# A change to a kernel

A Trainium2 kernel in raw Bass. Each change is traced through the code before it is run; then its result is given, and at the end why.

## The inputs

From the reference program:

~~~python
D_MODEL = 1024
BATCH = 1
SEQ = 256
DEPTH = 2
GRID_W = 64
CTX_LEN = 256
QBLK = 128
ROPE_THETA = 10000.0
EPS = 1e-6
NEG = -1e30
DH = 64
N_BRANCH = 4
BR_WIDTH = 8 * DH
H_A = 8
Q_LORA = 256
KV_LORA = 128
NOPE_A = 64
ROPE_A = 32
V_A = 64
H_B = 8
KV_B = 2
WINDOW = 128
H_C = 8
KH_MAX = 8
KW = 16
H_D = 8
KV_D = 2
D_FF = 256 * (-(-8 * D_MODEL // (3 * 256)))
MOD_CHUNKS = 6
IN_SPLITS = (
    ('a_cq', Q_LORA), ('a_ckv', KV_LORA), ('a_kr', ROPE_A),
    ('b_q', H_B * DH), ('b_k', KV_B * DH), ('b_v', KV_B * DH),
    ('c_q', H_C * DH), ('c_k', H_C * DH), ('c_v', H_C * DH),
    ('d_q', H_D * DH), ('d_k', KV_D * DH), ('d_v', KV_D * DH),
    ('gate', N_BRANCH * D_MODEL),
)
IN_COLS = sum(w for _, w in IN_SPLITS)
kernel_name = 'hybrid_gated_mixer_dit'
_drawn_inputs = setup_inputs
def setup_inputs(seed: int = 0) -> dict:
    key = jax.random.key(seed)
    ks = jax.random.split(key, 23)
    f32 = jnp.float32
    def nrm(k, shape, std):
        return jax.random.normal(k, shape, f32) * std
    def gain(k, n):
        return 1.0 + 0.05 * jax.random.normal(k, (DEPTH, n), f32)
    L = DEPTH
    return {
        'x': nrm(ks[0], (BATCH, SEQ, D_MODEL), 1.0),
        'c': nrm(ks[1], (BATCH, D_MODEL), 1.0),
        'ctx': nrm(ks[2], (BATCH, CTX_LEN, D_MODEL), 1.0),
        'c_ctx': nrm(ks[3], (D_MODEL,), 1.0),
        'w_mod': nrm(ks[4], (L, D_MODEL, MOD_CHUNKS * D_MODEL), 0.5 * D_MODEL ** -0.5),
        'b_mod': nrm(ks[5], (L, MOD_CHUNKS * D_MODEL), 0.02),
        'g_pre_mix': gain(ks[6], D_MODEL),
        'g_post_mix': gain(ks[7], D_MODEL),
        'g_pre_ffn': gain(ks[8], D_MODEL),
        'g_post_ffn': gain(ks[9], D_MODEL),
        'w_in': nrm(ks[10], (L, D_MODEL, IN_COLS), D_MODEL ** -0.5),
        'g_a_q': gain(ks[11], Q_LORA),
        'g_a_kv': gain(ks[12], KV_LORA),
        'w_a_uq': nrm(ks[13], (L, Q_LORA, H_A * (NOPE_A + ROPE_A)), Q_LORA ** -0.5),
        'w_a_ukv': nrm(ks[14], (L, KV_LORA, H_A * (NOPE_A + V_A)), KV_LORA ** -0.5),
        'sink_b': nrm(ks[15], (L, H_B), 0.5),
        'rpb_c': nrm(ks[16], (L, H_C, 2 * KH_MAX - 1, 2 * KW - 1), 0.2),
        'g_d_q': gain(ks[17], DH),
        'g_d_k': gain(ks[18], DH),
        'w_branch': nrm(ks[19], (L, N_BRANCH, BR_WIDTH, D_MODEL), BR_WIDTH ** -0.5),
        'w_out': nrm(ks[20], (L, D_MODEL, D_MODEL), D_MODEL ** -0.5),
        'w_ffn_in': nrm(ks[21], (L, D_MODEL, 2 * D_FF), D_MODEL ** -0.5),
        'w_ffn_out': nrm(ks[22], (L, D_FF, D_MODEL), D_FF ** -0.5),
    }
def setup_inputs(seed=0):
    import zlib
    import numpy as np
    out = dict(_drawn_inputs(seed))
    spreads = {}
    factors = {'g_pre_mix': 3.043,
     'g_post_ffn': 2.845,
     'g_a_q': 8.0,
     'g_a_kv': 4.893,
     'sink_b': 64.0,
     'rpb_c': 6.678,
     'g_d_q': 8.0,
     'g_d_k': 8.0}
    for name, (base, spread) in spreads.items():
        noise = np.random.default_rng([zlib.crc32(name.encode()), seed]).standard_normal(out[name].shape)
        drawn = base * np.exp(spread * noise) if base else spread * noise
        out[name] = jnp.asarray(drawn.astype(out[name].dtype))
    for name, factor in factors.items():
        out[name] = (out[name] * factor).astype(out[name].dtype)
    return out
~~~

## The kernel

This version passes the check below. Parts that the changes do not touch are left out, as marked.

~~~python
from contextlib import ExitStack
import math
import numpy as np
import concourse.bass as bass
from concourse import mybir
ALU = mybir.AluOpType
ACT = mybir.ActivationFunctionType
F32 = mybir.dt.float32
F32R = mybir.dt.float32r
AX_X = mybir.AxisListType.X
P = 128
DEPTH, D, SEQ, CTX, DFF, DH = 2, 1024, 256, 256, 2816, 64
NTOK = SEQ + CTX
KT = D // P
GRID = 64
# ... lines 16 to 20 left out
WIDTHS = (('a_cq', QL), ('a_ckv', KVL), ('a_kr', ROPE), ('b_q', 512), ('b_k', 128), ('b_v', 128),
          ('c_q', 512), ('c_k', 512), ('c_v', 512), ('d_q', 512), ('d_k', 128), ('d_v', 128), ('gate', 4 * D))
OFF = {}
for _n, _w in WIDTHS:
    OFF[_n] = sum(w for _, w in WIDTHS[:len(OFF)])
FT = DFF // P
PIECE = 512
W_RING = 5
L_RING = 4
EX_AFTER = 2000
DEN_AFTER = 5000
PV_AFTER = 5000
MOD_RATE = (0.2, 0.8, 1.6, 0.9)
MOD_COST = {'modw': (0, 0.96, 1.93), 'modsum': (0, 0.3, 0.3)}
# ... lines 35 to 42 stand in the diff
AHEAD = 4
MOD_COLS = 256
MOD0 = 16 * P
MOD0_DVE = 6 * P
MOD0_ROWS = ((5, MOD0_DVE, 512), (6, MOD0_DVE + 512, 512), (7, MOD0_DVE + 1024, 256))
ROWS = 85
CONST = {}
for _n, _w in (('ident', 128), ('ones', 1), ('power', 8), ('rotB', 128), ('rotA', 128), ('cosB', 256), ('sinB', 256),
# ... lines 51 to 53 left out
NFIRST, NKEPT, NCONST = CONST['power'][1], CONST['halves'][1], CONST['maskB'][1]
O_HI, O_LO, Q_AT, K_AT, V_AT, PT_AT = 0, 8192, 16384, 18432, 20480, 22528
ARENA = PT_AT + 4096
M_HI, M_LO = Q_AT, Q_AT + KT * NTOK
SUMS_AT = M_LO + KT * NTOK
H_HI, H_LO = 0, FT * NTOK
CQ_HI, CQ_LO, CKV_HI, CKV_LO = O_HI + 6144, O_HI + 7168, O_LO + 6144, O_LO + 6656
BIAS_AT = (O_HI + 4096, O_LO + 4096)
BIAS = 4 * 384
QUARTER = 4 * NTOK
# ... lines 64 to 70 stand in the diff
    'mod0': ('mod0_dve', 'mod0_pe'), 'mod0row': ('mod0_row_act', 'mod0_row_dve'), 'mod0sum': ('mod0_sum',), 'init': (),
    'modw': ('mod_first', 'mod_acc'), 'modsum': ('mod_sum',), 'modadd': ('mod_ready',), 'coef': ('coef_ready',),
    'xsq': ('x_squares',), 'ysq': ('ysq_done',), 'zsq': ('zsq_done',), 'hz': ('hz_done',),
    'yadd': ('y_added',), 'zadd': ('z_added',), 'hadd': ('h_added',), 'sums': ('first_sums',), 'sums_rest': ('sums_done',),
    'wide': ('stat_wide',), 'moment': ('moment_part', 'moment_part', 'moment_part', 'moment_part', 'moment_ready'),
    'pow': ('stat_rstd',), 'gmm': ('piece_used',), 'mstat': ('stat_mean', 'stat_rstd'),
    'stat': ('stat_sum', 'stat_mean', 'stat_rstd', 'stat_wide'),
    'bcast': ('rstd_bcast',), 'apS': ('ap_scaled',), 'apA': ('ap_full', 'ap_hi'), 'apB': ('ap_lo',),
    'post': ('post_scaled', 'h_new'),
    'evac': ('raw_ready',), 'evacsq': ('rawsq_ready',), 'gn': ('normed',), 'rot': ('rotated',),
    'rope': ('rope_sin', 'rope_cos', 'roped'), 'qks': ('op_hi', 'op_lo'), 'vtr': ('v_turned',), 'vs': ('v_hi', 'v_lo'),
    'tab': (), 'bias': ('bias_full', 'bias_hi', 'bias_lo'),
    'sc': ('scores',), 'sc2': ('scores',), 'second': ('scores',), 'mx': ('max_ready', 'negmax_ready'), 'ex': ('exp_done',),
    'sinksum': ('sum_ready',), 'den': ('rec_ready', 'prob_ready'),
    'tr': ('p_turned',), 'trs': ('pt_hi', 'pt_lo'), 'pv': ('pv_done',), 'ov': ('o_hi', 'o_lo'),
    'gsig': ('gate_tanh',), 'gmul': ('gate_mul',), 'gacc': ('gate_acc',), 'ms': ('m_hi', 'm_lo'),
    'yev': ('y_ready',), 'fsig': ('ffn_sig', 'ffn_silu'), 'fh': ('ffn_h', 'hid_hi', 'hid_lo'),
    'tout': ('out_turned', 'out_copied'),
}
class ModPlan:
    def __init__(self, p):
        self.p, self.owed, self.todo, self.per = p, 0.0, [], MOD_COLS // P
        self.fresh, self.free_after, self.layer, self.late = 0, None, 0, []
# ... lines 94 to 96 left out
    def enter(self, layer, free_after):
        self.layer, self.owed = layer, 0.0
        self.fresh, self.free_after = RINGS['mod1' if layer else 'mod'], free_after
    def rest(self, l):
        while self.late or self.todo and self.todo[0][1][0] <= l:
            self.some(1) if l == 0 else self.point(2)
        self.p.mods_done.append([key for kind, key, _ in self.p.steps if kind == 'modw'][-1])
    def weigh(self, key, j, sides):
        p, ring = self.p, 'mod1' if key[0] else 'mod'
# ... lines 106 to 117 left out
    def some(self, rate):
        first = True
        self.owed += rate
        while self.todo and self.todo[0][1][0] == self.layer and self.owed >= 1:
# ... lines 122 to 126 left out
            first = False
# ... lines 128 to 133 left out
        self.late = [(key, left - 1) for key, left in self.late]
# ... lines 135 to 148 left out
class Plan:
    def __init__(self):
        self.steps, self.tile = [], {}
        self.slot, self.freed, self.users = {}, {}, {r: [] for r in RINGS}
# ... lines 153 to 157 left out
        self.made.update((name, key) for name in SIGNALS[kind])
# ... lines 159 to 164 left out
        self.slot[ring, key] = len(users) % n
        self.freed[ring, key] = users[-n] if len(users) >= n else ()
        users.append(frees)
    def gemm(self, key, pieces, src, kt_of, rows, n, frees, need=(), ring='acc'):
        self.take(ring, key, *frees)
        self.tile[key] = dict(pieces=pieces, src=src, kt=kt_of, rows=rows, n=n, need=need, ring=ring)
        out = []
        for j, _ in enumerate(pieces):
            out.append(('mm', (key, j), {}))
        return out
# ... lines 175 to 184 left out
def build_plan():
    p = Plan()
    S = p.steps
# ... lines 188 to 194 left out
        for k, ring, frees, c0, cols, n in members:
            p.take(ring, k, *frees)
            p.tile[k] = dict(group=key, ring=ring, rows=cols, n=n)
    def apply(nm, l, which, n, first, posts=None):
# ... lines 199 to 258 left out
    for l in range(DEPTH):
        last = l == DEPTH - 1
        nq = SEQ if last else NTOK
        ckv, kr, cq = (l, 'ckv'), (l, 'kr'), [(l, 'cq', 0), (l, 'cq', 1)]
        nm, first = (l, 'pre_mix'), ('first', l, 'mix')
# ... lines 264 to 273 left out
        def proj(name, key, n, c0=0, cols=P, halves=None, frees=(), need=None):
# ... lines 275 to 278 left out
        kgen, items, of_unit, first_head = {}, [], [], {}
# ... lines 280 to 291 left out
        def piece_cost(n, kts=4):
            return 3 * kts * n
        TURN = 4 * 256
        def pieces_then(make, cost, count=2):
            steps = []
            def first():
# ... lines 298 to 300 left out
        def chain(key, kind, n, make, ring, gen, free, rows=P, g=None):
# ... lines 302 to 331 left out
        def v_chain(key, gen, free, wide, make=None):
# ... lines 333 to 339 left out
            def store():
                p.take('V', gen, free)
                p.step('vs', key, wide=wide, dst=gen)
            if make:
                out += pieces_then(make, piece_cost(NTOK))
            return out + [(0, evac), (TURN, turn), (0, store)]
        def projection(u):
            _, b, j = u
# ... lines 348 to 351 left out
            if b == 'A':
                key, qkey = (l, 'A', 'kv', j), (l, 'A', 'q', j)
                def kv():
                    S.extend(p.gemm(key, [dict(w='ukv', l=l, h=j)], 'ckv', lambda _: range(1), P, NTOK,
                                    [('op_lo', key), ('raw_ready', key)], {0: [('op_lo', ckv)]}))
                def kstore():
                    p.take('K', gen, kfree)
                    p.step('qks', key, src='acc', rows=(0, NOPE), n=NTOK, dst=('K', gen))
                qs = chain(qkey, 'A', nq, lambda: p.gemm(
                    qkey, [dict(w='uq', l=l, h=j)], 'cq', lambda _: range(2), DA, nq, [('raw_ready', qkey)],
                    {0: [('op_lo', cq[1]), ('op_lo', cq[0])]}), 'Q', u, qfree, rows=DA)
                vs = v_chain(key, gen, vfree, DH)
                return [*qs[:3], (piece_cost(NTOK, 1), kv), vs[0], qs[3], (0, kstore), vs[1], qs[4], vs[2]]
# ... lines 365 to 367 left out
            done = 'op_lo' if b == 'C' else 'rawsq_ready' if b == 'D' else 'raw_ready'
            qkey, nkey, vkey = ((l, b, x, j) for x in 'qkv')
            qs = chain(qkey, b, nq, lambda: proj(low + '_q', qkey, nq, c0=j * P, halves=halves,
                                                 frees=[(done, qkey)]), 'Q', u, qfree, g=(l, 83))
            if gen != u and j:
                return qs
            ks = chain(nkey, b, NTOK, lambda: proj(low + '_k', nkey, NTOK, c0=own, frees=[(done, nkey)]),
                       'K', gen, kfree, g=(l, 84))
# ... lines 376 to 389 stand in the diff
            p.step('bias', (u, i), l=l)
        def table(u, i):
            p.take('tab', (u, i), ('bias_full', (u, i)))
            p.step('tab', (u, i))
        def emit(item_no):
            k = item_no
            if 2 <= k < len(items) + 2:
                it2 = items[k - 2]
                g = it2[:3]
                if it2[3] == 0:
                    p.take('PT', g, ('pv_done', g))
# ... lines 401 to 403 left out
            if k < len(items):
                it = items[k]
                if it[0][1] == 'A':
                    p.take('S', it, ('exp_done', it))
                    p.step('sc', it)
                elif it[1] == first_head[it[0]]:
                    other = items[k + 1]
                    p.take('S', it, ('exp_done', it))
                    p.take('S', other, ('exp_done', other))
# ... lines 413 to 416 left out
                p.take('small', it, ('prob_ready', it))
                p.step('mx', it)
        def emit_den(k):
            if k < len(items):
                if items[k][0][1] == 'B':
                    p.step('sinksum', items[k])
                p.step('den', items[k])
        def emit_pv(k):
            if 2 <= k < len(items) + 2 and (items[k - 2][2] == 'c' or items[k - 2][3] == 1):
                g = items[k - 2][:3]
                p.take('pv', g, ('o_lo', g))
                p.step('pv', g)
                p.step('ov', g)
        per = len(items) // 4
        def gate(dt, n):
            k = (l, dt, n)
            steps = []
            def first():
# ... lines 435 to 446 stand in the diff
            end = items[(n + 1) * per - 1][:3]
            steps = []
            def first():
                steps.extend(halved(p.gemm(('up', k), [dict(w='w_branch', l=l, b=n, row=0, nk=4, cols=P, starts=[dt * P])],
                                           'O', lambda _: range(4 * n, 4 * n + 4), P, nq, [('gate_mul', k)],
                                           {0: [('o_lo', end)]})))
                S.append(steps.pop(0))
            def mul():
                if n:
                    p.take('fil', ('gate', k), ('gate_acc', k))
                p.step('gmul', k, n=nq)
                if n:
                    p.step('gacc', k, n=nq)
            return [(piece_cost(nq) / 2, first, 'acc'), (piece_cost(nq) / 2, lambda: S.append(steps.pop(0)), None), (0, mul, None)]
        class Filler:
            def __init__(self):
                self.todo, self.late, self.open = [], [], False
            def flush(self):
                while self.late:
                    self.late.pop(0)()
            def ready(self, owed):
                if not self.todo or owed < self.todo[0][0] / 2:
                    return False
                ring = self.todo[0][2]
                if ring and not p.ready(ring):
                    self.flush()
                return not ring or p.ready(ring)
            def half(self):
                return bool(self.todo) and self.open
            def piece(self):
                cost, make, _ = self.todo.pop(0)
                make()
                self.open = not self.open
                self.flush()
                while self.todo and not self.todo[0][0]:
                    self.late.append(self.todo.pop(0)[1])
                return cost
            def rest(self):
                while self.todo:
                    self.ready(math.inf)
                    self.piece()
                self.flush()
        fill = Filler()
        def base_cost(k):
            c = 0
            if k < len(items):
                both = items[k][0][1] != 'A'
                if not both or items[k][1] == first_head[items[k][0]]:
                    c += 3 * NTOK if items[k][2] == 'x' else 6 * CTX
            if 2 <= k < len(items) + 2:
                c += TURN
                if items[k - 2][2] == 'c' or items[k - 2][3] == 1:
# ... lines 499 to 509 stand in the diff
            lo, hi = 0, sum(forced) + work
            for _ in range(60):
                mid = (lo + hi) / 2
                lo, hi = (mid, hi) if sum(max(0, mid - f) for f in forced) < work else (lo, mid)
            return [max(0, lo - f) for f in forced]
        def run_slot(k, micro, owed):
            emit(k)
            spent, ex, den, pv, turn = 0, k >= len(items), False, False, 0
            if l == 0:
                mods.some(MOD_RATE[min(k // per, 3)])
            micro = list(micro)
            while micro or fill.ready(owed):
                more = fill.ready(owed) or fill.half()
                if micro and (not micro[0][0] or not more or turn == 0):
                    cost, make = micro.pop(0)
                    make()
                    if cost:
                        fill.flush()
                        turn = 1
                else:
                    cost, turn = fill.piece(), 0
                    owed -= cost
                spent += cost
                if not ex and spent >= EX_AFTER:
                    p.step('ex', items[k])
                    ex = True
                if ex and not den and spent >= DEN_AFTER:
                    emit_den(k)
                    den = True
                if ex and not pv and spent >= PV_AFTER:
                    emit_pv(k)
                    pv = True
            if not ex:
                p.step('ex', items[k])
            if not den:
                emit_den(k)
            if not pv:
                emit_pv(k)
            fill.flush()
            for make in kept.get(k, ()):
                make()
            return owed
        p.kgen.update(kgen)
        fill.todo = [step for dt in range(AT_START[l]) for step in gate(dt, 0)]
# ... lines 554 to 561 left out
        def latent_rstd(nm, n):
            p.take('acc', ('bc', nm), ('normed', nm))
            p.step('bcast', nm, n=n)
        def latent_store(k, nm, n, col, dst):
            p.step('gn', k, bc=nm, n=n, g=(l, col))
            p.step('qks', k, src='raw', rows=(0, P), n=n, dst=dst)
        def gate_piece():
            fill.piece()
            fill.piece()
        latent(ckv, NTOK)
        p.take('rawk', kr, ('op_hi', kr), ('op_lo', kr))
        p.step('evac', kr, rows=(0, DA), n=NTOK)
        latent_sum(ckv, [ckv], KVL, NTOK)
        latent(cq[0], nq)
        gate_piece()
        latent_rstd(ckv, NTOK)
        latent(cq[1], nq)
        latent_sum(cq[1], cq, QL, nq)
        latent_store(ckv, ckv, NTOK, 82, ('ckv', 0))
        gate_piece()
        latent_rstd(cq[1], nq)
        p.take('acc', ('rot', kr), ('rope_sin', kr))
        p.step('rot', kr, rows=DA, t='A', normed=False)
        fill.flush()
        gate_piece()
        if l:
            gate_piece()
            fill.flush()
        for t, k in enumerate(cq):
            latent_store(k, cq[1], nq, 80 + t, ('cq', t))
        p.take('tmp', ('rope', kr), ('roped', kr))
        p.step('rope', kr, rows=DA, t='A')
        p.step('qks', kr, src='raw', rows=(NOPE, DA), n=NTOK, dst=('kr', 0))
# ... lines 595 to 597 left out
        fill.flush()
        for cost, micro in projection((l, 'A', 0)):
            if cost == TURN:
                gate_piece()
            micro()
        fill.rest()
        n_slots = len(items) + 3
        micros, kept, bias_at, table_at = [[] for _ in range(n_slots)], {}, {}, {}
        at_item = 0
        for un, mine in enumerate(of_unit):
            if un + 1 < len(units):
                u2 = (l, *units[un + 1][:2])
# ... lines 610 to 616 stand in the diff
                        table_at[at_item + len(mine) - 4 + i] = (u2, i)
            at_item += len(mine)
        forced = [base_cost(k) + sum(c for c, _ in micros[k]) for k in range(n_slots)]
        for n in range(4):
            a, b = n * per + 3 if n else 0, (n + 1) * per + 3
            gates = [gate(dt, of) for of, d0, d1 in GATES[l][n] for dt in range(d0, d1)]
            ups = [up(dt, n - 1) for dt in range(KT)] if n else []
            for i, steps in enumerate(ups):
                fill.todo += steps
                if i:
                    for g in gates[(i - 1) * len(gates) // (KT - 1):i * len(gates) // (KT - 1)]:
                        fill.todo += g
            if not n:
                fill.todo += [step for steps in gates for step in steps]
            quota, owed = levels(forced[a:b], sum(c for c, _, _ in fill.todo)), 0
            for k in range(a, b):
# ... lines 633 to 636 left out
                owed = run_slot(k, micros[k], owed + quota[k - a])
            fill.rest()
        if l == 0:
            mods.rest(0)
        for dt in range(KT):
            for _, stage, _ in up(dt, 3):
                stage()
            if dt:
                p.step('ms', (l, dt - 1), n=nq)
# ... lines 646 to 655 stand in the diff
                if dt == KT - 2 and which == 1 and not ends:
                    mods.rest(l + 1)
                    for g in range(3):
                        p.step('coef', (l + 1, g))
                p.step('yev', key, n=nq, l=l, which=which)
                for what in whats:
                    if 0 < dt < KT - 1:
                        p.take('tmp' if what == 'hz' else 'fil', (what, key), (what[0] + '_added', key))
                    elif dt == KT - 1:
                        p.take('tmp' if what != 'ysq' else 'fil', (what, key), ('first_sums' if what == 'ysq' else 'sums_done', nmo))
                    p.step(what, key, n=nq)
                for what in whats if 0 < dt < KT - 1 else ():
                    p.step(what[0] + 'add', key, n=nq)
        nmo = (l, 'post_mix')
        output(nmo, l, 0, lambda dt: [dict(w='w_out', l=l, row=4 * j, nk=4, cols=P, starts=[dt * P]) for j in range(2)],
               'M', lambda j: range(4 * j, 4 * j + 4), {j: [('m_lo', (l, 4 * j + 3))] for j in range(2)})
        nm2, first = (l, 'pre_ffn'), ('first', l, 'ffn')
        ks = [(l, f) for f in range(2)]
        group(first, [(('fa', ks[0]), 'acc', [('ffn_silu', ks[0])], 0, P, nq), (('fa', ks[1]), 'acc', [('ffn_silu', ks[1])], P, P, nq),
                      (('fb', ks[0]), 'spare', [('ffn_h', ks[0])], 2 * P, P, nq),
                      (('fb', ks[1]), 'merge', [('ffn_h', ks[1])], 3 * P, P, nq)],
              [dict(w='w_ffn_in', l=l, row=kt, nk=1, cols=4 * P, starts=[0, DFF]) for kt in range(KT)],
              nm2)
        turnover(nmo, nm2, l, 1, nq, first)
        if not last:
            mods.enter(1, ('sums', 'first_sums', nmo))
        def sigmoid(k):
            p.take('tmp', ('ffn', k), ('ffn_h', k))
            p.step('fsig', k, n=nq)
        def hidden(k):
            p.take('fil', ('ffn', k), ('hid_lo', k))
            p.step('fh', k, n=nq)
        def pieces(made):
            for st in made:
                S.append(st)
# ... lines 691 to 720 left out
        for half in range(2):
            p.take('acc', ('tout', tt, half), ('out_copied', (tt, half)))
            p.step('tout', (tt, half))
    use = [key for kind, key, _ in S if kind in ('mm', 'mm_a', 'gmm')]
    for key in use:
# ... lines 726 to 732 left out
    order, done, first, used = [], 0, 0, set()
    for st in S:
        if st[0] in ('mm', 'mm_a', 'gmm', 'mod0sum') or st[0] == 'mstat' and st[1] != (0, 'pre_mix'):
# ... lines 736 to 743 left out
    p.steps = order
    at = {(kind, key): i for i, (kind, key, _) in enumerate(order)}
    mod_keys = [[key for kind, key, _ in order if kind == 'modw' and key[0][0] == l] for l in range(DEPTH)]
    loads = [(at['split', use[i - L_RING]] if i >= L_RING else -1, 0, 'piece', key) for i, key in enumerate(use)]
    for ring, keys in zip(('mod', 'mod1'), mod_keys):
        for i, key in enumerate(keys):
# ... lines 750 to 759 left out
def build(nc, x, c, ctx, c_ctx, w_mod, b_mod, g_pre_mix, g_post_mix, g_pre_ffn, g_post_ffn, w_in, g_a_q, g_a_kv,
          w_a_uq, w_a_ukv, sink_b, bias_rows, g_d_q, g_d_k, w_branch, w_out, w_ffn_in, w_ffn_out, consts, out):
    plan = build_plan()
    steps, tile = plan.steps, plan.tile
    weights = dict(w_in=w_in, w_mod=w_mod, w_branch=w_branch, w_out=w_out, w_ffn_in=w_ffn_in, w_ffn_out=w_ffn_out)
    count, total = {}, {}
    for kind, key, f in steps:
# ... lines 767 to 770 left out
    for what, key in plan.loads:
# ... lines 772 to 782 left out
    with ExitStack() as es:
        def sb(name, shape, dt=F32):
            return es.enter_context(nc.sbuf_tensor(name, shape, dt))
        sem = {name: es.enter_context(nc.semaphore(name)) for name in total}
        load_sem = [es.enter_context(nc.semaphore(f"load{k}")) for k in range(L_RING)]
        mod_load = [es.enter_context(nc.semaphore(f"mod_load{k}")) for k in range(RINGS['mod1'])]
# ... lines 789 to 801 left out
        U = [sb(f"U{a}", [P, KT, NTOK], F32R) for a in ('hi', 'lo')]
# ... lines 803 to 806 left out
        with ExitStack() as over:
            parts = [over.enter_context(nc.sbuf_tensor(name, shape, F32)) for name, shape in (
# ... lines 809 to 811 left out
                ('mod_ring1', [P, RINGS['mod1'], 2, MOD_COLS]), ('norm_sum', [P, 4, NTOK]))]
# ... lines 813 to 817 left out
        load_ring = sb("load_ring", [P, L_RING, PIECE])
        w_ring = sb("w_ring", [P, W_RING, 2, PIECE], F32R)
# ... lines 820 to 823 left out
        tab = sb("tab", [P, 2, 384])
# ... lines 825 to 827 left out
        flat = tab[:, :, :].rearrange("p a b -> p (a b)")
# ... lines 829 to 833 left out
        mod = sb("mod", [P, DEPTH, 48, 2])
# ... lines 835 to 838 left out
        small = sb("small", [P, 2, 12])
        bank = [es.enter_context(nc.psum_tensor(f"bank{i}", [P, 512], F32)) for i in range(8)]
        def const(name, rows_=P):
            return C[0:rows_, CONST[name][0]:CONST[name][1]]
        ident = const('ident')
        def sums_at(j, tt):
            at = max(j - 1, 0) * 4 + tt
            return (bank[5] if j else pv_bank)[:, at:at + 1]
        def bc_bank(nm):
            return bank[3 + plan.slot['bc', ('bc', nm)]] if ('bc', ('bc', nm)) in plan.slot else acc(('bc', nm))
# ... lines 849 to 854 stand in the diff
        def t_bank(it):
            return bank[5]
        pv_bank, mod0_bank = bank[7], bank[4]
        def mod_w(key):
            return mod_ring1[:, mod_slot(plan, key)] if key[0][0] else mod_places[mod_slot(plan, key)][:, :, :]
        def mod_sum(key, side):
            return (mod_sums1 if key[0] and key[1] // 2 % 2 else mod_sums0)[:, side, :]
        def mod_bank(key):
            return acc(('mod', key))
        def raw(key):
            if ('rawk', key) in plan.slot:
                return Y[:, BT_AT:BT_AT + NTOK]
            at = RAW_AT + plan.slot['raw', key] * NTOK
            return Y[:, at:at + NTOK]
        def gate_tile(key):
            l, dt, _ = key
            ring = gate_ring(key)
            if ring == 'gate0':
                per, n = (6, SEQ) if l else (3, NTOK)
                at = 2 * QUARTER + dt % per * n
                return under[dt // per][:, at:at + n]
            if ring == 'gate2':
                return macc(key)[:, SEQ:NTOK]
            return H[:, dt, 0:NTOK] if l == 0 else H[:, dt, SEQ:NTOK]
# ... lines 879 to 882 left out
        def prob(ring, it):
            at = (P_AT if ring == 'P' else PN_AT) + plan.slot[ring, it] * NTOK
            return Y[:, at:at + NTOK]
        def z(at, n=NTOK):
            return Z[:, at:at + n]
        def o_tile(part, i):
            return z((O_HI, O_LO)[part] + i * NTOK)
        def staged(ring, gen, part):
            at = {'Q': Q_AT, 'K': K_AT, 'V': V_AT}[ring] + (2 * plan.slot[ring, gen] + part) * NTOK
# ... lines 892 to 894 left out
        def bias_r(u, i, part):
            at = BIAS_AT[plan.slot['bias', u]] + (2 * i + part) * 384
            return z(at, 384)
        def operand(src, part, kt, n):
            if src == 'U':
                return U[part][:, kt, 0:n]
            at = {'cq': (CQ_HI, CQ_LO), 'ckv': (CKV_HI, CKV_LO), 'O': (O_HI, O_LO), 'M': (M_HI, M_LO),
# ... lines 902 to 932 left out
        def split_places(eng, key, f):
# ... lines 934 to 936 left out
            if f['src'] == 'acc':
                eng.wait_ge(sem['piece_used'], count['piece_used', last_piece(key)])
                src = acc(key)[r0:r1, 0:n]
            else:
                ready = 'roped' if ('roped', key) in count else 'normed'
                eng.wait_ge(sem[ready], count[ready, key])
                src = raw(key)[r0:r1, 0:n]
# ... lines 944 to 971 left out
        def _(sp):
# ... lines 973 to 993 left out
            for what, key in plan.loads:
# ... lines 995 to 1006 left out
                if what == 'mod':
# ... lines 1008 to 1010 left out
                    if key in plan.mod_after:
                        _, name, k_ = plan.mod_after[key]
# ... lines 1013 to 1021 left out
                done = load_sem[plan.slot['load', key]]
# ... lines 1023 to 1038 left out
            for tt in range(SEQ // P):
                sp.wait_ge(sem['out_copied'], count['out_copied', (tt, 1)])
                sp.dma_start(out[0, tt * P:(tt + 1) * P, :], Y[:, tt * D:(tt + 1) * D]).then_inc(s_out, 16)
            sp.wait_ge(s_out, 16 * (SEQ // P))
        n_rows = 16 * DEPTH * 12
        @block.gpsimd
        def _(pool):
# ... lines 1046 to 1098 left out
                    pool.tensor_tensor(w_ring[:, slot, 1, 0:sz], load_ring[:, plan.slot['load', key], 0:sz],
                                       w_ring[:, slot, 0, 0:sz].bitcast(F32), ALU.subtract).then_inc(sem['w_lo_pool'], 1)
# ... lines 1101 to 1118 left out
        def _(act):
            for kind, key, f in steps:
# ... lines 1121 to 1148 left out
                elif kind in ('ysq', 'zsq'):
# ... lines 1150 to 1152 left out
                    if kind == 'ysq':
                        act.wait_ge(sem['piece_used'], count['piece_used', last_piece(('y', key))])
                        act.activation(sum_place(kind, key)[:, 0:n], acc(('y', key))[:, 0:n],
                                       ACT.Square).then_inc(sem['ysq_done'], 1)
                    else:
                        act.wait_ge(sem['y_ready'], count['y_ready', key])
                        act.activation(sum_place(kind, key)[:, 0:n], y_tile(key[1])[:, 0:n],
                                       ACT.Square).then_inc(sem['zsq_done'], 1)
                elif kind == 'yev':
                    n = f['n']
                    act.wait_ge(sem['piece_used'], count['piece_used', last_piece(('y', key))])
                    act.wait_ge(sem['coef_ready'], count['coef_ready', (f['l'], 1 + f['which'])])
# ... lines 1165 to 1168 left out
                    ins.then_inc(sem['y_ready'], 1)
                elif kind == 'apA':
# ... lines 1171 to 1173 left out
                    act.wait_ge(sem['coef_ready'], count['coef_ready', (f['l'], 2 * f['which'])])
# ... lines 1175 to 1177 left out
                    for side in range(f['n'] // SEQ):
                        r = slice(side * SEQ, (side + 1) * SEQ)
                        ins = act.activation(u[:, r], tmp[:, plan.slot['tmp', k2], r], ACT.Identity,
                                             bias=shift(f['l'], f['which'], kt, side),
# ... lines 1182 to 1184 left out
                    act.activation(U[0][:, kt, 0:f['n']], u[:, 0:f['n']], ACT.Copy).then_inc(sem['ap_hi'], 1)
                elif kind in ('evac', 'evacsq'):
                    r0, r1 = f['rows']
                    n = f['n']
                    act.wait_ge(sem['piece_used'], count['piece_used', last_piece(key)])
                    src = acc(key)[r0:r1, 0:n]
                    if kind == 'evac':
                        for name, k_ in plan.freed.get(('raw', key), ()):
                            act.wait_ge(sem[name], count[name, k_])
                        act.activation(raw(key)[r0:r1, 0:n], src, ACT.Copy).then_inc(sem['raw_ready'], 1)
# ... lines 1195 to 1203 left out
                elif kind == 'vs':
# ... lines 1205 to 1207 left out
                    dst, src = v_places(key, f, 0)
                    act.activation(dst, src, ACT.Copy).then_inc(sem['v_hi'], 1)
                elif kind == 'tab':
# ... lines 1211 to 1215 left out
                    act.dma_start(tab[:, k], bias_rows[l, 2 * j + i]).then_inc(s_tab[k], 16)
# ... lines 1217 to 1225 left out
                elif kind == 'ex':
# ... lines 1227 to 1234 left out
                    for i, (a, b) in enumerate(ss):
                        ins = act.activation(prob('P', key)[:, a:b], s_bank(key)[:, a:b], ACT.Exp,
                                             bias=sm[:, 2 + i:3 + i], scale=scale_of(key), accum_out=sm[:, 4 + i:5 + i])
                    ins.then_inc(sem['exp_done'], 1)
                elif kind == 'trs':
# ... lines 1240 to 1242 left out
                    dst, src = pt_places(key, 0)
                    act.activation(dst, src, ACT.Copy).then_inc(sem['pt_hi'], 1)
                elif kind == 'ov':
# ... lines 1246 to 1248 left out
                        act.wait_ge(sem['piece_used'], count['piece_used', (done, 0)])
                    dst, src, _ = o_places(key)
                    act.activation(dst, src, ACT.Copy).then_inc(sem['o_hi'], 1)
                elif kind == 'gsig':
                    n = f['n']
                    act.wait_ge(sem['piece_used'], count['piece_used', last_piece(('gate', key))])
# ... lines 1255 to 1258 left out
                    act.activation(gate_tile(key)[:, 0:n], acc(('gate', key))[:, 0:n],
                                   ACT.Tanh, scale=0.5).then_inc(sem['gate_tanh'], 1)
# ... lines 1261 to 1268 left out
                    act.wait_ge(sem['piece_used'], count['piece_used', last_piece(('fa', key))])
# ... lines 1270 to 1278 left out
                elif kind == 'tout':
                    tt, half = key
                    act.wait_ge(sem['out_turned'], count['out_turned', key])
                    at = tt * D + half * 512
# ... lines 1283 to 1285 left out
        def _(dve):
            for kind, key, f in steps:
# ... lines 1288 to 1327 left out
                    dve.tensor_tensor(w_ring[:, slot, 1, 0:sz], load_ring[:, plan.slot['load', key], 0:sz],
                                      w_ring[:, slot, 0, 0:sz].bitcast(F32), ALU.subtract).then_inc(sem['w_lo_dve'], 1)
# ... lines 1330 to 1348 left out
                elif kind == 'modadd':
                    l, _ = key
# ... lines 1351 to 1362 left out
                elif kind == 'coef':
# ... lines 1364 to 1368 left out
                    if g != 1:
                        at = (8, 0, 32)[g]
                        ins = dve.scalar_tensor_tensor(out=coef[:, l, g, :, 0:ns], in0=mod[:, l, at:at + 8, 0:ns], scalar=1.0,
                                                       in1=gain(g), op0=ALU.add, op1=ALU.mult)
                    if g:
                        at = (0, 16, 40)[g]
# ... lines 1375 to 1383 left out
                        dve.wait_ge(sem[f['after'][0]], count[f['after']])
# ... lines 1385 to 1403 left out
                elif kind == 'moment':
# ... lines 1405 to 1409 left out
                    dve.tensor_tensor(a, bank[5][:, 4:4 + m], r, ALU.mult).then_inc(sem['moment_part'], 1)
# ... lines 1411 to 1420 left out
                elif kind == 'hz':
                    nm, dt = key
                    n = f['n']
                    dve.wait_ge(sem['y_ready'], count['y_ready', key])
# ... lines 1425 to 1444 left out
                elif kind == 'apB':
# ... lines 1446 to 1448 left out
                    dve.tensor_tensor(U[1][:, kt, 0:n], fil[:, plan.slot['fil', ('ap', nm, kt)], 0:n],
                                      U[0][:, kt, 0:n].bitcast(F32), ALU.subtract).then_inc(sem['ap_lo'], 1)
                elif kind == 'post':
# ... lines 1452 to 1455 left out
                    dve.wait_ge(sem['y_ready'], count['y_ready', key])
# ... lines 1457 to 1459 left out
                elif kind == 'gn':
                    n = f['n']
                    l, col = f['g']
                    dve.wait_ge(sem['rstd_bcast'], count['rstd_bcast', f['bc']])
                    dve.wait_ge(sem['raw_ready'], count['raw_ready', key])
# ... lines 1465 to 1485 left out
                elif kind == 'vs':
                    dve.wait_ge(sem['v_hi'], count['v_hi', key])
                    dst, src = v_places(key, f, 1)
                    hi, _ = v_places(key, f, 0)
                    dve.tensor_tensor(dst, src, hi.bitcast(F32), ALU.subtract).then_inc(sem['v_lo'], 1)
# ... lines 1491 to 1524 left out
                elif kind == 'den':
# ... lines 1526 to 1528 left out
                    at = 4
                    if key[0][1] == 'B':
                        dve.wait_ge(sem['sum_ready'], count['sum_ready', key])
                        at = 8
                    dve.reciprocal(sm[:, 10:10 + m], sm[:, at:at + m]).then_inc(sem['rec_ready'], 1)
                elif kind == 'trs':
                    dve.wait_ge(sem['pt_hi'], count['pt_hi', key])
                    dst, src = pt_places(key, 1)
                    hi, _ = pt_places(key, 0)
                    dve.tensor_tensor(dst, src, hi.bitcast(F32), ALU.subtract).then_inc(sem['pt_lo'], 1)
                elif kind == 'ov':
                    dve.wait_ge(sem['o_hi'], count['o_hi', key])
                    hi, src, lo = o_places(key)
                    dve.tensor_tensor(lo, src, hi.bitcast(F32), ALU.subtract).then_inc(sem['o_lo'], 1)
                elif kind == 'gmul':
                    l, dt, n_ = key
                    n = f['n']
                    dve.wait_ge(sem['gate_tanh'], count['gate_tanh', key])
                    dve.wait_ge(sem['piece_used'], count['piece_used', last_piece(('up', key))])
# ... lines 1548 to 1571 left out
                    dve.wait_ge(sem['piece_used'], count['piece_used', last_piece(('fb', key))])
# ... lines 1573 to 1578 left out
        def _(pe):
# ... lines 1580 to 1584 left out
            for kind, key, f in steps:
# ... lines 1586 to 1594 left out
                elif kind == 'xin':
# ... lines 1596 to 1599 left out
                    for tt in range(NTOK // P):
                        at = tt * D + key * P
                        ins = pe.transpose(acc(('xin', key))[:, tt * P:(tt + 1) * P], Y[:, at:at + P], ident)
                    ins.then_inc(sem['xin_turned'], 1)
                elif kind in ('mm', 'mm_a', 'mm_b'):
# ... lines 1605 to 1607 left out
                    kts = list(g['kt'](j))
# ... lines 1609 to 1617 left out
                    half = (len(kts) + 1) // 2
# ... lines 1619 to 1624 left out
                        ins.then_inc(sem['piece_used'], 1)
# ... lines 1626 to 1671 left out
                elif kind == 'sums':
# ... lines 1673 to 1678 left out
                    pe.wait_ge(sem['ysq_done'], count['ysq_done', (key, KT - 1)])
# ... lines 1680 to 1709 left out
                    ins.then_inc(sem['piece_used'], 1)
# ... lines 1711 to 1730 left out
                elif kind == 'vtr':
# ... lines 1732 to 1734 left out
                    pe.wait_ge(sem['raw_ready'], count['raw_ready', key])
# ... lines 1736 to 1739 left out
                elif kind == 'sc':
# ... lines 1741 to 1743 left out
                    pe.wait_ge(sem['op_lo'], count['op_lo', (u[0], 'kr')])
# ... lines 1745 to 1756 left out
                elif kind == 'sc2':
                    u, _, side, qt = key
# ... lines 1759 to 1769 left out
                    for t in range(1 if side == 'x' else 2):
                        qs = slice(qt * P, (qt + 1) * P) if side == 'x' else slice(SEQ + t * P, SEQ + (t + 1) * P)
                        ks = slice(0, NTOK) if side == 'x' else slice(SEQ, NTOK)
# ... lines 1773 to 1779 left out
                    for i, it in enumerate(both if biased else ()):
# ... lines 1781 to 1783 left out
                        else:
                            pe.wait_ge(sem['bias_lo'], count['bias_lo', (u, i)])
                            at = (2 - 2 * qt) * GRID
# ... lines 1787 to 1813 left out
                elif kind == 'tout':
                    tt, half = key
# ... lines 1816 to 1823 left out
def constant_table():
# ... lines 1825 to 1828 left out
    def rope(d, rows_):
        half = d // 2
# ... lines 1831 to 1874 left out
def kernel(**inputs):
# ... lines 1876 to 1879 left out
    for name in _INS:
# ... lines 1881 to 1883 left out
        args.append(nc.dram_tensor(f"in_{name}", a.shape, mybir.dt.from_np(a.dtype), kind="ExternalInput").ap())
    arrays["in_consts"] = constant_table()
    args.append(nc.dram_tensor("in_consts", (P, NCONST), F32, kind="ExternalInput").ap())
# ... lines 1887 to 1890 left out
~~~

## The check

Each version is built for the chip and then run in the instruction-level simulator with its race detector on. The run must end, and the outputs must be finite and agree with the reference within bounds. A version can fail by a data race, a semaphore race, a deadlock, NaN or inf, wrong values, a read of memory that it has not written, or a refusal by the build. The simulator fills memory that was never written with NaN and refuses most reads of bytes that still belong to an earlier tile.

## Change 1, to the kernel above

~~~diff
--- before.py
+++ after.py
@@ -35,8 +35,7 @@
 MOD_US = 1.2
 SET_PLACES = {('A', 9): (0, 0, 0, 0, 0, .45, .5, .5, .7), ('B', 7): (0, .1, .2, .35, .35, .6, .7),
               ('D', 9): (0, .1, .2, .3, .3, .45, .55, .75, .8),
-              ('D', 24): (0, 0, 0, 0, 0, .17, .17, .17, .17, .17, .17, .34, .34, .34, .34, .51, .51, .51, .51, .51, .68, .68, .84,
-                          .84)}
+              ('D', 24): (-.2, -.2, -.2, -.2, -.2, 0, 0, 0, 0, 0, 0, .17, .17, .34, .34, .4, .4, .5, .51, .51, .76, .76, .76, .84)}
 AT_START = (3, 4)
 GATES = ((((0, AT_START[0], KT), (1, 0, 4)), ((1, 4, KT),), ((2, 0, KT),), ((3, 0, KT),)),
          (((0, AT_START[1], KT), (1, 0, KT)), ((2, 0, KT),), (), ((3, 0, KT),)))
@@ -64,7 +63,7 @@
 RAW_AT, P_AT, PN_AT, BT_AT = 0, 1536, 2560, 3584
 FARENA = 4096
 RINGS = {'acc': 3, 'raw': 3, 'rawk': 1, 'tmp': 2, 'fil': 2, 'gate0': 14, 'gate': 8, 'gate2': 8, 'Q': 2, 'K': 2, 'V': 2, 'S': 2, 'P': 2, 'Pn': 2, 'T': 1,
-         'PT': 2, 'pv': 1, 'w': W_RING, 'load': L_RING, 'merge': 1, 'spare': 1, 'bc': 2, 'bias': 2, 'tab': 2, 'small': 2, 'mod': 2, 'mod1': 4}
+         'PT': 2, 'pv': 1, 'w': W_RING, 'load': L_RING, 'merge': 1, 'half': 2, 'spare': 1, 'bc': 2, 'bias': 2, 'tab': 2, 'small': 2, 'mod': 2, 'mod1': 4}
 SIGNALS = {
     'xin': ('xin_turned', 'xin_done'), 'cin': ('c_sig', 'c_silu', 'c_turned', 'c_done'),
     'par': ('par_turned', 'par_done'), 'mm': ('piece_used',), 'mm_a': (), 'mm_b': ('piece_used',), 'split': ('w_hi',),
@@ -376,14 +375,14 @@
             vs = v_chain(vkey, gen, vfree, P, lambda: proj(low + '_v', vkey, NTOK, c0=own,
                                                            frees=[('raw_ready', vkey)]))
             if b == 'C':
-                return ks + qs + vs
+                return vs[:5] + ks + qs + vs[5:]
             if b == 'B':
                 return ks[:5] + qs[:4] + [ks[5], qs[4]] + vs[:5] + [qs[5], ks[6], vs[5], qs[6], vs[6]]
             k_raw, k_sum, k_norm, k_rot, k_store = ks[4:]
             q_raw, q_sum, q_norm, q_rot, q_store = qs[4:]
             v_raw, v_turn, v_store = vs[4:]
-            return ks[:4] + [k_raw, *qs[:2], k_sum, *qs[2:4], q_raw, k_norm, q_sum] + vs[:4] \
-                + [v_raw, q_norm, k_rot, k_store, v_turn, q_rot, q_store, v_store]
+            return ks[:4] + [k_raw, *qs[:2], k_sum, *qs[2:4], q_raw, k_norm, q_sum, q_norm, k_rot, k_store, q_rot, q_store] \
+                + vs[:4] + [v_raw, v_turn, v_store]
         def bias_steps(u, i):
             if i == 0:
                 p.take('bias', u, ('scores', last_item[u]))
@@ -435,12 +434,13 @@
                 steps.extend(halved(p.gemm(
                     ('gate', k), [dict(w='w_in', l=l, row=4 * j, nk=4, cols=P, starts=[OFF['gate'] + n * D + dt * P])
                                   for j in range(2)],
-                    'U', lambda j: range(4 * j, 4 * j + 4), P, nq, [('gate_tanh', k)], ring='merge')))
+                    'U', lambda j: range(4 * j, 4 * j + 4), P, nq, [('gate_tanh', k)],
+                    {0: [('raw_ready', kr)]}, 'half' if l else 'merge')))
                 S.append(steps.pop(0))
             def sig():
                 p.take(gate_ring(k), k, ('gate_mul', k))
                 p.step('gsig', k, n=nq)
-            return [(piece_cost(nq) / 2, first, 'merge')] + [(piece_cost(nq) / 2, lambda: S.append(steps.pop(0)), None)] * 3 \
+            return [(piece_cost(nq) / 2, first, 'half' if l else 'merge')] + [(piece_cost(nq) / 2, lambda: S.append(steps.pop(0)), None)] * 3 \
                 + [(0, sig, None)]
         def up(dt, n):
             k = (l, dt, n)
@@ -499,11 +499,11 @@
                     c += 12 * SEQ if items[k - 2][2] == 'x' else 6 * SEQ
             return c
         def spread_over(micro, slots, of):
-            whole, gone, out = sum(c for c, _ in micro), 0, [[] for _ in range(slots)]
+            whole, gone, out = sum(c for c, _ in micro), 0, {}
             places = SET_PLACES.get((of, len(micro)))
             for i, (c, make) in enumerate(micro):
                 at = places[i] * slots if places else (gone + c / 2) * (slots - .5) / whole
-                out[min(slots - 1, int(at))].append((c, make))
+                out.setdefault(min(slots - 1, math.floor(at)), []).append((c, make))
                 gone += c
             return out
         def levels(forced, work):
@@ -610,7 +610,8 @@
                 micro = projection(u2)
                 if len(micro) > 9 or u2[1] == 'A':
                     kept[at_item + len(mine) - 1] = [micro.pop()[1]]
-                micros[at_item:at_item + len(mine)] = spread_over(micro, len(mine), u2[1])
+                for at, steps in spread_over(micro, len(mine), u2[1]).items():
+                    micros[at_item + at] += steps
                 if units[un + 1][0] == 'C':
                     for i in range(2):
                         bias_at[at_item + len(mine) - 2 + i] = (u2, i)
@@ -646,10 +647,17 @@
         p.step('ms', (l, KT - 1), n=nq)
         def output(nmo, l, which, pieces_of, src, kts, need, ends=False):
             whats = ('ysq',) if ends else ('ysq', 'zsq', 'hz')
+            def products(dt):
+                key = (nmo, dt)
+                return p.gemm(('y', key), pieces_of(dt), src, kts, P, nq, [('y_ready', key), ('ysq_done', key)],
+                              need if dt == 0 else {})
+            ahead = 0 if which else 3
+            runs = [products(dt) for dt in range(ahead)]
+            for steps in runs:
+                S.append(steps.pop(0))
             for dt in range(KT):
                 key = (nmo, dt)
-                for st in p.gemm(('y', key), pieces_of(dt), src, kts, P, nq,
-                                 [('y_ready', key), ('ysq_done', key)], need if dt == 0 else {}):
+                for st in runs[dt] if dt < ahead else products(dt):
                     S.append(st)
                     if which == 1 and not ends:
                         mods.point(MOD_US)
@@ -849,6 +857,9 @@
         def acc(key):
             if ('spare', key) in plan.slot:
                 return bank[5]
+            if ('half', key) in plan.slot:
+                at = SEQ * plan.slot['half', key]
+                return bank[6][:, at:at + SEQ]
             return bank[6] if ('merge', key) in plan.slot else bank[plan.slot['acc', key]]
         def s_bank(it):
             return bank[3 + plan.slot['S', it]]
~~~

### Trace

1. The hunks in diff order.
- SET_PLACES ('D', 24): new fractions, the first five negative (-.2).
- RINGS gains 'half': 2. Nothing else takes that ring yet.
- `projection`: branch C is now `vs[:5] + ks + qs + vs[5:]`. Branch D runs all K and Q steps before V. Both touch rings acc, raw, K, Q, V.
- `gate`: adds need `{0: [('raw_ready', kr)]}` and uses ring 'half' for l = 1, 'merge' for l = 0. The piece tuple names the same ring.
- `spread_over`: returns a dict and uses floor, so negative slots are kept. Its caller adds lists into `micros[at_item + at]`.
- `output`: for which = 0, three y gemms are taken up front and the first step of each is issued before the loop.
- `acc`: a key in 'half' maps to `bank[6][:, at:at + SEQ]`, with at = 0 or 256.

2. D places. There are 24 fractions: 5 + 6 + 2 + 2 + 2 + 1 + 1 + 2 + 3 = 24. The D list is ks[:4] (4), k_raw, qs[0:2], k_sum, qs[2:4], q_raw, k_norm, q_sum, q_norm, k_rot, k_store, q_rot, q_store (18 so far), vs[:4], v_raw, v_turn, v_store (25). If `len(micro) > 9` the last is popped, giving 24. The table matches and keeps order, since the values never fall.

3. Does a negative slot index off the list? With 6 items in a unit, floor(-1.2) = -2, so `micros[at_item - 2]` lies in the previous unit's items. Only an index below zero at un = 0 would wrap, and a first D unit comes after other units, since the prologue projects `(l, 'A', 0)`. The five early steps are four K pieces and k_raw, which take acc and raw but not K. The K store is at .4 or later, inside its own unit. `run_slot` makes each micro in list order, and an earlier projection's steps in the same slot were added first. The exact neighbours in the raw ring depend on `units`, which is left out, so a wait cycle there cannot be excluded but no printed line shows one.

4. Branch D order. k_norm now comes before q_norm, then k_rot, k_store, q_rot, q_store, and only then V. Raw users in order are k, q, v in a ring of 3, so v_raw waits for a raw user three back, from before k. Each step still follows its own predecessor: q_norm after q_sum, k_rot after k_norm. No step is lost or doubled.

5. Branch C. `vs[:5]` is four pieces and v_raw; then K, Q, v_turn and v_store. K and Q evacuate from acc (`done = 'op_lo'`), so they use no raw slot. V's acc is released by `raw_ready`, signalled by v_raw before K starts. C passes this reading.

6. `output` with ahead = 3. acc has 3 slots. The three takes give y0, y1, y2 one bank each, in ring order. Each gemm has pieces j = 0 and 1, both 'mm'. Piece 0 of y0, y1 and y2 is issued first, then piece 1 of y0 in the loop. Do open accumulation groups share a bank? acc slots 0, 1, 2 are three separate banks, so each `first_mm` clears only its own bank. y3 is taken in the loop at dt = 3, after y0's `yev` and `ysq`, so its freed list names signals already issued.

7. The needs in that run. y0 piece 0 needs `m_lo` (l, 3), and piece 1 needs `m_lo` (l, 7). y1 and y2 piece 0 carry no need, but the PE is in order and y0 piece 0 stood before them, reading kt 0 to 3. Their piece 1 follows y0 piece 1 and its wait. `ms` (l, 7) is stepped before `output`, so the signal's producer does not depend on these matmuls.

8. The gate need. kr is evacuated by `p.step('evac', kr, ...)` before the first `gate_piece()`. 'evac' signals `raw_ready`, and `count['raw_ready', kr]` exists. The producer is on ACT and needs only kr's own products. No cycle appears. The need guards bank 6 against the former 'merge' holder, since the first two 'half' takes have an empty freed list. Which member of the first group holds 'merge' is in left-out lines; kr is the likely one given this need.

9. Operand legality of the halves. nq for l = 1 is SEQ = 256, so one half is 256 fp32 = 1024 bytes; both fill 2048 bytes, one bank. `acc(('gate', key))[:, 0:n]` with n = 256 stays inside the slice. Bytes of gate i and gate i + 1 are disjoint.

10. Accumulation bits. Gate i + 1's first matmul clears the bits of the whole bank on all four quadrants. Is gate i still open then? The filler pops four steps of one gate before the next gate's first, so gate i is complete, and clearing bits leaves its data intact. The values survive that.

11. Who may touch bank 6 while gate i + 1 writes? Layer 1 start: gate 0 takes slot 0 and runs its four steps over two `gate_piece()` calls. Its `sig` goes to `late`, and a `fill.flush()` emits 'gsig', ACT reading `acc(('gate', key))[:, 0:n]`, bank 6 columns 0 to 255, after `piece_used` of gate 0. The third `gate_piece()` starts gate 1 in slot 1, bank 6 columns 256 to 511. Its freed is `users[-n] if len(users) >= n else ()`; with n = 2 and one user it is empty. Its only added wait is `raw_ready` of kr, already met. So the PE may write columns 256 to 511 while ACT still reads columns 0 to 255.

12. A middle trip. Gate 2 takes slot 0 with freed = gate 0's `gate_tanh`. It does not wait for gate 1's tanh, which reads columns 256 to 511. Thus gate i + 1's freed list holds only tanh i - 1, and tanh i stays unordered against it unless another wait orders them. Even where `piece()` is called in a row, `make()` of the next gate comes before `self.flush()` emits the sig, so nothing in step order closes it. With 'merge' (size 1) every gate after a layer's first waited for the tanh before it; this wait is what the change removes.

13. Is disjointness of columns enough? The Trainium skill's PSUM page says two engines in the same bank and 32-partition quadrant at once raise a collision even at disjoint columns, reads are mostly wrong, and guarding must be by bank and quadrant. Both accesses cover all 128 partitions of bank 6, so all four quadrants overlap.

14. Layer 1's later 'merge' user, ('fb', ks[1]), does not wait on the half ring, but it follows the gated merge, `ms`, and the y outputs, each of which depends on the tanh values. That order holds transitively.

15. Weighing. The unordered PE write and ACT read of bank 6 occur at layer 1's second gate on every plan. Matmul writes follow directly, and a tanh over 256 columns takes long enough to overlap them. The raw-ring order of early D steps is the lesser doubt. The forecast is a PSUM bank conflict reported as a data race; the remaining chance of passing rests on the detector comparing bytes only.

Verdict before the run: it fails with a data race (chance of passing: 32 in 100).

### Result

The version failed with a data race.

~~~text
PsumBankConflict: PSUM bank conflict (core 0): PE WRITE(bank6) and the earlier Activation READ(bank6) both use PSUM bank 6, partitions 0-31, and nothing orders them: the earlier instruction is Activation instruction #1004 and engine PE is only synchronized with Activation instructions through #1001.
Prior Instruction I-6463 : ACT Activation wait:S[piece_used]>=330 out=[dt.float32@under0_set+4096:[[5632, 128], [1, 256]]] in=[dt.float32@bank6_set:[[512, 128], [1, 256]], 0, 0.5, 0] func=ActivationFunctionType.Tanh  update:S[gate_tanh]++1
Current Instruction I-22480 :  PE Matmult wait:S[w_lo_dve]>=191 out=[dt.float32@bank6_set+256:[[512, 128], [1, 256]]] in=[dt.float32r@Uhi_set:[[4096, 128], [1, 256]], dt.float32r@w_ring_set:[[5120, 128], [1, 128]]] start_tensor_calc=True stop_tensor_calc=False tile_size=(128, 128) tile_position=(0, 0) 
~~~

## Trying a fix

Steps 11 to 13 found it: the Matmult at `bank6_set+256` is gate 1 in slot 1, the Activation #1004 reading `bank6_set` is gate 0's Tanh, and PE is ordered only through #1001. No bank stands free, so each gate must wait for the tanh before it, as 'merge' provides.

~~~diff
--- before.py
+++ after.py
@@ -64,5 +64,5 @@
 FARENA = 4096
 RINGS = {'acc': 3, 'raw': 3, 'rawk': 1, 'tmp': 2, 'fil': 2, 'gate0': 14, 'gate': 8, 'gate2': 8, 'Q': 2, 'K': 2, 'V': 2, 'S': 2, 'P': 2, 'Pn': 2, 'T': 1,
-         'PT': 2, 'pv': 1, 'w': W_RING, 'load': L_RING, 'merge': 1, 'half': 2, 'spare': 1, 'bc': 2, 'bias': 2, 'tab': 2, 'small': 2, 'mod': 2, 'mod1': 4}
+         'PT': 2, 'pv': 1, 'w': W_RING, 'load': L_RING, 'merge': 1, 'spare': 1, 'bc': 2, 'bias': 2, 'tab': 2, 'small': 2, 'mod': 2, 'mod1': 4}
 SIGNALS = {
     'xin': ('xin_turned', 'xin_done'), 'cin': ('c_sig', 'c_silu', 'c_turned', 'c_done'),
@@ -436,10 +436,10 @@
                                   for j in range(2)],
                     'U', lambda j: range(4 * j, 4 * j + 4), P, nq, [('gate_tanh', k)],
-                    {0: [('raw_ready', kr)]}, 'half' if l else 'merge')))
+                    {0: [('raw_ready', kr)]}, 'merge')))
                 S.append(steps.pop(0))
             def sig():
                 p.take(gate_ring(k), k, ('gate_mul', k))
                 p.step('gsig', k, n=nq)
-            return [(piece_cost(nq) / 2, first, 'half' if l else 'merge')] + [(piece_cost(nq) / 2, lambda: S.append(steps.pop(0)), None)] * 3 \
+            return [(piece_cost(nq) / 2, first, 'merge')] + [(piece_cost(nq) / 2, lambda: S.append(steps.pop(0)), None)] * 3 \
                 + [(0, sig, None)]
         def up(dt, n):
@@ -858,7 +858,4 @@
             if ('spare', key) in plan.slot:
                 return bank[5]
-            if ('half', key) in plan.slot:
-                at = SEQ * plan.slot['half', key]
-                return bank[6][:, at:at + SEQ]
             return bank[6] if ('merge', key) in plan.slot else bank[plan.slot['acc', key]]
         def s_bank(it):
~~~

With 'merge' of size 1, every layer 1 gate takes the previous gate's `gate_tanh` as its freed signal, and `('fb', ks[1])` joins the same chain. Before a gate starts, `ready` flushes the pending sig, as it did in the passing kernel. The earlier D steps, the C order and the three y products stay. Layer 0 already ran with them; the remaining risk is a wait cycle or race in layer 1 that the bank conflict hid. Chance of passing: 87 in 100.

The patched version passed the check.

The pass confirms that ordering the layer 1 gates in bank 6 ends the conflict; the patched version was not run on a chip. It cures the fault, giving up the overlap of a tanh with the next gate's matmuls. "every layer 1 gate" is false of the first, whose freed signal is that of the earlier 'merge' user. "`ready` flushes the pending sig" is false of `gate_piece`, which calls `piece` directly. The patched run does not test the retained need on kr alone, since the 'merge' ring adds its own wait.

## Why change 1 failed

The deciding rule comes from the Trainium skill's PSUM page: two engines must be ordered per bank and quadrant, even at disjoint columns. Before the change, the one-slot 'merge' ring gave that order, since each layer 1 gate after the first waited, at its first matmul, for the previous gate's `gate_tanh`.

A chip would be harmed where the accesses overlap in time: the PSUM page measured collisions for TensorE writes against ScalarE reads at disjoint columns, with error 1004 and mostly wrong reads. This kernel on a chip: not run.

The trace in hindsight. The forecast was right and by the real cause; step 11 decided it, with step 13 supplying the bank rule. One side remark in step 3 is wrong: it puts the K store "inside its own unit", but `spread_over` lays the steps of `projection(u2)` over the items of the unit before u2, so the store at .4 falls in that earlier unit's slots. The forecast does not rest on it. Step 3 left the raw ring open because `units` is not printed. The patched version keeps the D table, the C and D orders and the early y pieces of `output`, so its pass settles those doubts for this check. Step 8's guess that kr held 'merge' before stays unproved. In the run of change 1, layer 1's first gate had an empty freed list and the kr need, and it reached its Tanh with no conflict reported; other waits may have given that order. In the patched version the 'merge' ring again waits for its earlier user, whoever that was. Step 15's doubt that the detector compares bytes only is settled: it reports by bank and partitions.

To carry over. When one PSUM bank is split into column halves to double-buffer matmul output, check that each new half's matmuls are also ordered, directly or through other waits, against the other half's reader wherever the two share a 32-partition quadrant. Freeing slots two back orders bytes, not the bank.
